# A change to a kernel

A Trainium2 kernel in raw Bass. Each change is traced through the code before it is run; then its result is given, and at the end why.

## The inputs

From the reference program:

~~~python
D_MODEL = 1024
BATCH = 1
SEQ = 512
DEPTH = 1
GRID_W = 64
CTX_LEN = 256
N_MOD = 6
DIFF_HEADS = 4
DIFF_DH = 64
DIFF_VD = 2 * DIFF_DH
ATTN_WIDTH = DIFF_HEADS * DIFF_VD
HY_WIDTH = D_MODEL - ATTN_WIDTH
HY_ORDER = 2
HY_DIRS = 2
HY_EMB_DIM = 33
HY_BANDS = (HY_EMB_DIM - 1) // 2
HY_FILTER_ORDER = 64
HY_DECAY_TARGET = 1e-2
HY_FAST_DECAY_PCT = 0.3
HY_SLOW_DECAY_PCT = 1.5
Q_COLS = DIFF_HEADS * 2 * DIFF_DH
K_COLS = Q_COLS
V_COLS = ATTN_WIDTH
HY_COLS = (HY_ORDER + 1) * HY_WIDTH
IN_COLS = Q_COLS + K_COLS + V_COLS + HY_COLS
MIX_WIDTH = ATTN_WIDTH + HY_WIDTH
D_FF = 2816
SHORT_CONV = 3
ROPE_BASE = 10000.0
QBLOCK = 128
EPS = 1e-6
F32 = jnp.float32
MEM_LEN = 256
MIX_WIDTH_2 = D_MODEL
HGRN_WIDTH = MIX_WIDTH_2 // 2
MLSTM_WIDTH = MIX_WIDTH_2 - HGRN_WIDTH
HGRN_HEADS = 4
HGRN_HEAD_DIM = HGRN_WIDTH // HGRN_HEADS
MLSTM_HEADS = 4
MLSTM_HEAD_DIM = MLSTM_WIDTH // MLSTM_HEADS
CONV_WIDTH = 5
XATTN_HEADS = 4
XATTN_HEAD_DIM = D_MODEL // XATTN_HEADS
CHUNK = 64
def setup_inputs(seed=0):
    out = dict(first_inputs(seed))
    for name, value in second_inputs(seed + 1).items():
        if name != "x":
            out[name + "_2"] = value
    return out
def setup_inputs(seed=0):
    import zlib
    import numpy as np
    out = dict(_drawn_inputs(seed))
    spreads = {}
    factors = {'norm_mix': 8.0,
     'norm_ffn': 8.0,
     'lam_q1': 8.0,
     'lam_k1': 8.0,
     'lam_q2': 3.715,
     'lam_k2': 24.747,
     'subln': 8.0,
     'hy_conv_b': 8.0,
     'hy_freq': 8.0,
     'hy_norm': 8.0,
     'ffn_conv_b': 8.0,
     'norm_xattn_2': 8.0,
     'norm_mem_2': 7.825,
     'hgrn_norm_2': 2.779,
     'mlstm_conv_b_2': 8.0,
     'mlstm_norm_2': 3.15,
     'norm_mlp_2': 6.518}
    for name, (base, spread) in spreads.items():
        noise = np.random.default_rng([zlib.crc32(name.encode()), seed]).standard_normal(out[name].shape)
        drawn = base * np.exp(spread * noise) if base else spread * noise
        out[name] = __import__('jax').numpy.asarray(drawn.astype(out[name].dtype))
    for name, factor in factors.items():
        out[name] = (out[name] * factor).astype(out[name].dtype)
    return out
~~~

## The kernel

This version passes the check below. Parts that the changes do not touch are left out, as marked.

~~~python
import math
from contextlib import ExitStack
import concourse.bass as bass
from concourse import mybir
import numpy as np
F32 = mybir.dt.float32
I32 = mybir.dt.int32
ALU = mybir.AluOpType
ACT = mybir.ActivationFunctionType
AX = mybir.AxisListType.X
P = 128
D = 1024
L = 512
CTX = 256
MEM = 256
KD = D // P
NT = L // P
HEADS = 4
DH = 64
KEYS = CTX + L
FFT = KEYS // P
HW = 512
HC = HW // P
# ... lines 24 to 41 left out
PCOL = {}
# ... lines 43 to 48 left out
NCON = 0
for _n, _w in CONSTS:
# ... lines 51 to 82 stand in the diff
            j += [f"norm_o_{(n - 3) // NT}"]
    for o in range(2):
# ... lines 85 to 92 stand in the diff
    j += ["norm_ffn"]
# ... lines 94 to 101 left out
    for n, kind in enumerate(slabs2):
# ... lines 103 to 154 left out
    return out
# ... lines 156 to 164 stand in the diff
        s += [("up", n, f"up_{4 * n + 3}") for n in range(a, a + FFH[half] // 2)]
# ... lines 166 to 170 left out
    s += [("xo", n, f"out3_{4 * n + 3}") for n in range(2)]
# ... lines 172 to 183 stand in the diff
def norm_plan():
# ... lines 185 to 205 left out
    dft_z = np.concatenate([np.cos(arg), -np.sin(arg)], axis=1).astype(f32)
    arg = turns(odd, half, 4 * L)
    idft = (np.concatenate([np.cos(arg), -np.sin(arg)]) / L).astype(f32)
    times = np.linspace(0.0, 1.0, L, dtype=f32)[taps]
    return {"dft_k": dft_k, "dft_z": dft_z, "idft_y": idft, "neg_taps": np.ascontiguousarray(-times.reshape(NT, P).T)}
def two_blocks(nc, io, out_dram):
    tables = {n: nc.inline_tensor(v, name="table_" + n).ap() for n, v in transform_tables().items()}
    jobs = job_plan()
    slabs, slab_list = slab_plan()
    norms = norm_plan()
# ... lines 216 to 218 left out
    with ExitStack() as ctx:
        def sb(name, shape, dt=F32):
            return ctx.enter_context(nc.sbuf_tensor(name, shape, dt))
        sems = {}
        def sem(name):
            if name not in sems:
                sems[name] = ctx.enter_context(nc.semaphore(name))
            return sems[name]
# ... lines 227 to 230 left out
        arena = sb("arena", [P, TILES, 512])
        arena_at = nc.sbuf_base - 4 * TILES * 512
        par = sb("params", [P, NPAR])
        con = sb("consts", [P, NCON])
        ones = sb("ones", [P, P])
        masks = sb("level_masks", [P, len(LEVELS), P], mybir.dt.uint8)
        silu = sb("silu_c", [P, KD, 2])
        mod = sb("mod", [P, 48, 2])
        gain_x = sb("gain_x", [P, KD])
# ... lines 240 to 242 left out
        lam = sb("lam", [P, 4])
        stat = sb("softmax_stats", [P, 2, 16])
        refs = sb("hgrn_refs", [P, 4, 16])
# ... lines 246 to 251 stand in the diff
            return arena[:, a:a + n, :]
        def parts(name, a, n):
            return nc.alloc_sbuf_tensor_at(name, [P, n, 512], R32, offset=arena_at + 4 * 512 * a)[:]
        def tile(a):
            return arena[:, a, :]
# ... lines 257 to 262 left out
        def cc(name):
# ... lines 264 to 270 stand in the diff
        ctxT = words(8, KD * CTX).rearrange("p (k t) -> p k t", k=KD)
        Kre = [tiles(16 + 9 * o, 4) for o in range(2)]
        Kim = [tiles(20 + 9 * o, 4) for o in range(2)]
# ... lines 274 to 280 stand in the diff
        hc = words(52, KD * CTX).rearrange("p (k t) -> p k t", k=KD)
# ... lines 282 to 288 stand in the diff
        Y = tiles(70, 8)
        sin_u, sin_n = tile(70), tile(71)
        hT = [tile(72), tile(73), tile(74)]
        dec = [tile(75), tile(76)]
# ... lines 293 to 295 left out
        cos, sin = tile(82), tile(83)
# ... lines 297 to 299 left out
        lam_in = words(80, 4 * DH).rearrange("p (a d) -> p a d", a=4)
# ... lines 301 to 309 stand in the diff
        xn, xn_lo, xn_hi = tiles(48, 8), parts("xn_lo", 48, 8), parts("xn_hi", 58, 8)
# ... lines 311 to 357 left out
        rstd_ready, normed = sem("rstd_ready"), sem("normed")
        def full(eng, name):
            eng.wait_ge(psum_full, jobs[name] + 1)
            return PS[jobs[name] % 8]
        def done(eng, name):
            eng.wait_ge(psum_full, jobs[name] + 1)
        def free(ins, name):
            ins.then_inc(psum_free[jobs[name] % 8], 1)
        def evicted(eng, name):
            eng.wait_ge(psum_free[jobs[name] % 8], jobs[name] // 8 + 1)
        def conditions(s):
            return 2 if s < 4 else 1
        def loaded(eng, name):
            eng.wait_ge(sem("ld_" + name), 16)
# ... lines 372 to 377 left out
        def high(kind, n):
# ... lines 379 to 385 stand in the diff
        for name, k, n in sq_list:
# ... lines 387 to 398 left out
        def _(sp):
            def load(dst, src, name):
                sp.dma_start(dst, src).then_inc(sem("ld_" + name), 16)
# ... lines 402 to 411 left out
            def put(s, dst, src):
                h = dst.shape[1] // 2
                for a, b in ((0, h), (h, dst.shape[1])):
                    sp.dma_start(dst[:, a:b], src[:, a:b]).then_inc(w_landed[s % 2], 16)
            def slab(kind, n, w, c0):
                s = slabs[kind, n][0]
# ... lines 418 to 427 stand in the diff
            load(tiles(82, 2), io["rope"].rearrange("(a p) t -> p a t", p=P), "rope")
# ... lines 429 to 431 left out
            slab("q", 0, io["w_in"], 0)
# ... lines 433 to 447 stand in the diff
            def up_slab(s, n):
                k = k8(s).rearrange("p k (a c) -> p k a c", a=2)
                for a in range(2):
                    src = up_v[:, :, a, 256 * n:256 * n + 256] if isinstance(n, int) else up_v[:, :, a, bass.ds(256 * n, 256)]
                    sp.dma_start(k[:, :, a, :], src).then_inc(w_landed[s % 2], 16)
# ... lines 453 to 499 left out
        def _(pe):
            mm = nc.tensor.matmul
            nxt = [0]
            def open_bank(name):
                n = jobs[name]
                if n >= 8:
                    pe.wait_ge(psum_free[n % 8], n // 8)
                return PS[n % 8]
            def begin(name):
                assert jobs[name] == nxt[0], (name, jobs[name], nxt[0])
                return open_bank(name)
            def end(ins):
                ins.then_inc(psum_full, 1)
                nxt[0] += 1
            def landed(kind, n):
                s = slabs[kind, n][0]
                pe.wait_ge(w_landed[s % 2], 32 * (s // 2 + 1))
                return W[:, s % 2, :].rearrange("p (k c) -> p k c", k=KD)
# ... lines 518 to 532 left out
            def product(name, w, m, rhs, width=L, kk=KD):
                ps = begin(name)
                for k in range(kk):
                    ins = mm(ps[:, 0:width], w[:, k, P * m:P * m + P], rhs[:, k, 0:width], start=k == 0, stop=k == kk - 1)
                end(ins)
            def split_slab(kind, n):
                pe.wait_ge(w_lo, 2 * split_no[kind, n] + 2)
                s, _, end_ = slab_halves(kind, n)[1]
                k = end_ // 256 if kind == "down" else KD
                return [w[:, 0:end_].rearrange("p (k c) -> p k c", k=k) for w in (high(kind, n), W_lo[:, s, :])]
# ... lines 543 to 555 left out
            def split_product(name, w, m, op, x2, width=L, order=range(KD)):
                ps = begin(name)
                c = slice(P * m, P * m + P)
                for n, k in enumerate(order):
                    operand(op, k)
                    ins = mm3(ps[:, 0:width], w[0][:, k, c], w[1][:, k, c], x2[0][:, k, 0:width], x2[1][:, k, 0:width],
                              n == 0, n == KD - 1)
                end(ins)
# ... lines 564 to 576 left out
            def first_products(kind, op, x2, width=L, middle=None, at=KD):
                w = split_slab(kind, 0)
                hi, lo = (lambda k, m, w_=w_: w_[:, k, P * m:P * m + P] for w_ in w)
# ... lines 580 to 593 stand in the diff
            loaded(pe, "w123")
            ps = begin("h1")
            end(mm(ps[0:64, :], w123[0:33, 0:64], posT[0:33, :].rearrange("p (i e) -> p e i", e=2), start=True, stop=True))
            for n in (1, 2):
# ... lines 598 to 605 stand in the diff
                for t in range(NT):
                    for d in range(2):
# ... lines 608 to 616 stand in the diff
                for parity in range(2):
                    ps = begin(f"K{'EO'[parity]}{c}_{o}_{m}")
# ... lines 619 to 646 stand in the diff
                    rotate("q")
                ps = begin(f"v_{t}")
                op, hi, lo, a = ("hc", hc_hi, hc_lo, P * t) if t < 2 else ("hx1", hx1_hi, hx1_lo, P * (t - 2))
                for k in range(KD):
# ... lines 651 to 656 stand in the diff
                    ps = begin(f"wt_{h}_{t}_{n}")
# ... lines 658 to 661 left out
            pe.wait_ge(sem("rope_done"), 2 * HEADS)
            for m in range(HEADS):
                evicted(pe, f"kc_{m}")
            for n in range(HEADS * NT + 3):
# ... lines 666 to 672 left out
# ... lines 673 to 686 stand in the diff
# ... lines 687 to 696 left out
            for o in range(2):
# ... lines 698 to 706 left out
                for m in range(HC):
                    for d, c in enumerate(("Zre", "Zim")):
# ... lines 709 to 712 left out
# ... lines 713 to 720 stand in the diff
# ... lines 721 to 1009 left out
        def _(act):
            A = nc.scalar.activation
            def copy(out, name, src):
                full(act, name)
                free(A(out, src, ACT.Copy), name)
            def log_exp_tables():
                act.preload_act_table_set("natural_log_exp_and_others")
            def split_w(kind, n):
                s = slabs[kind, n][0]
                act.wait_ge(w_landed[s % 2], 32 * (s // 2 + 1))
                for s_, a, b in slab_halves(kind, n):
                    A(high(kind, n)[:, a:b], W[:, s_, a:b], ACT.Copy).then_inc(w_hi, 1)
            def split_x(dst, src, bias=None):
                f = ACT.Copy if bias is None else ACT.Identity
                A(dst, src, f, **({} if bias is None else {"bias": bias})).then_inc(x_hi, 1)
            def norm_squares(name, src, width=L, before=None):
# ... lines 1026 to 1029 left out
                for k in range(n):
# ... lines 1031 to 1042 left out
                    A(dst[:, 0:width], src(k), ACT.Square).then_inc(sq_ready, 1)
            def norm_factor(name, width=L, features=D):
                first = norms[name][0]
                ps = full(act, name)
                if first:
                    act.wait_ge(normed, first)
                free(A(rstd[:, 0:width], ps[:, 0:width], ACT.Ln, scale=1.0 / features, bias=eps[:]), name)
                evicted(act, name)
                A(rstd[:, 0:width], rstd[:, 0:width], ACT.Exp, scale=-0.5).then_inc(rstd_ready, 1)
# ... lines 1052 to 1096 stand in the diff
                    if n:
                        act.wait_ge(sem("rope_done"), m + 1)
                    free(A(raw[:, m, :], ps[:], ACT.Copy), f"{c}_{m}")
            heads_out("k", 0)
            for m in range(HEADS):
# ... lines 1102 to 1113 stand in the diff
                        done(act, f"o_{h - 1}")
                    copy(wT[n][:, :, P * t:P * t + P], f"wt_{h}_{t}_{n}",
# ... lines 1116 to 1123 stand in the diff
                st = stat[:, n % 2, :]
                for m in (1, 0):
                    if m == 0 and n >= 2:
                        done(act, f"wt_{(n - 2) // NT}_{(n - 2) % NT}_1")
                    for e in range(2):
                        name = f"s_{h}_{t}_{m}_{e}"
                        ps = full(act, name)
                        A(abuf[n % 2][:, m, 384 * e:384 * e + 384], ps[:, 0:384], ACT.Exp, bias=st[:, 6 + m:7 + m],
                          scale=DH ** -0.5, accum_out=st[:, 8 + 2 * m + e:9 + 2 * m + e]).then_inc(
                              psum_free[jobs[name] % 8], 1)
            for n in range(HEADS * NT + 3):
                if n < HEADS * NT:
                    attention_exp(n)
# ... lines 1137 to 1143 stand in the diff
                        act.wait_ge(normed, norms[f"norm_o_{h - 1}"][0] + 1)
# ... lines 1145 to 1158 left out
            norm_stat("norm_hy", lambda k: u[:, k, :], features=HW, before=lambda k: act.wait_ge(sem("z_done"), HC + k + 1))
# ... lines 1160 to 1206 left out
                    gelu_tiles(half, 2, u_, None if u_ < last - 1 else ("down", 4 * half))
# ... lines 1208 to 1472 left out
        def _(dve):
# ... lines 1474 to 1481 left out
            def normalise(name, src, gain, dst, width=L, before=None):
                first, n = norms[name]
                rstd_is(name)
                for k in range(n):
                    if before:
                        before(k)
                    V.scalar_tensor_tensor(dst(k), src(k), gain(k), rstd[:, 0:width], ALU.mult, ALU.mult).then_inc(normed, 1)
            def split_w(kind, n):
                no = split_no[kind, n]
                for i, (s, a, b) in enumerate(slab_halves(kind, n)):
                    dve.wait_ge(w_hi, 2 * no + i + 1)
                    V.tensor_tensor(W_lo[:, s, a:b], W[:, s, a:b], high(kind, n)[:, a:b].bitcast(F32), ALU.subtract).then_inc(w_lo, 1)
            def split_x(name, k, lo, value, hi, shift=None):
                dve.wait_ge(x_hi, operand_no[name, k] + 1)
                if shift is None:
                    ins = V.tensor_tensor(lo, value, hi.bitcast(F32), ALU.subtract)
                else:
                    ins = V.scalar_tensor_tensor(lo, value, shift, hi.bitcast(F32), ALU.add, ALU.subtract)
                return ins.then_inc(x_lo, 1)
# ... lines 1501 to 1519 left out
            def spectrum_pair(o, c, m):
# ... lines 1521 to 1526 left out
                else:
# ... lines 1528 to 1541 stand in the diff
                    pf, pd = Psum_f[o][:, t, :], Diff_f[o][:, t, :]
                    n = 2 * (NT * o + t)
                    ps = full(dve, f_)
                    dve.wait_ge(sem("dec_ready"), n + 1)
                    V.tensor_tensor(pf, ps[:], dec[0], ALU.mult).then_inc(psum_free[jobs[f_] % 8], 1)
                    evicted(dve, f_)
                    ps = full(dve, b_)
                    dve.wait_ge(sem("dec_ready"), n + 2)
                    V.tensor_tensor(hb, ps[:], dec[1], ALU.mult).then_inc(psum_free[jobs[b_] % 8], 1)
                    evicted(dve, b_)
                    if t == 0:
                        link(V.memset(hb[0:1, :], 0.0))
# ... lines 1554 to 1606 stand in the diff
# ... lines 1607 to 1614 left out
                V.scalar_tensor_tensor(w, abuf[n % 2][:, 1, :], st[:, 14:15], w, ALU.mult, ALU.add).then_inc(sem("w_ready"), 1)
# ... lines 1616 to 1632 left out
            for n in range(HEADS * NT):
                if n + 1 < HEADS * NT:
# ... lines 1635 to 1646 stand in the diff
            for o, c, m in SPECTRA:
                evicted(dve, f"KO{c}_{o}_{m}")
            def fold(o, c):
# ... lines 1650 to 1653 left out
                V.tensor_tensor(folded[:, c, 0, :], z[:, 0:256], z[:, 511:255:-1], ALU.add).then_inc(sem("fold_done"), 1)
                V.tensor_tensor(folded[:, c, 1, :], z[:, 0:256], z[:, 511:255:-1], ALU.subtract).then_inc(sem("fold_done"), 1)
            dve.wait_ge(normed, sum(norms[f"norm_o_{HEADS - 1}"]))
            for c in range(HC):
                fold(0, c)
            for o in range(2):
                if o:
                    done(dve, "y_0_3")
                for m in range(HC):
# ... lines 1663 to 1672 left out
                    if m == HC - 1:
                        dve.wait_ge(sem("spec"), 2 * (HC * o + m + 1))
                        V.tensor_tensor(Y[:, m, :], Y[:, m, :], ta, ALU.subtract).then_inc(sem("y_last"), 1)
# ... lines 1676 to 1683 stand in the diff
# ... lines 1684 to 1697 left out
            normalise("norm_hy", lambda k: u[:, k, :], lambda k: pc("hy_norm", k), lambda k: mix[:, 4 + k, :])
# ... lines 1699 to 1705 stand in the diff
                free(V.scalar_tensor_tensor(x[:, m, :], ps[:], mod[:, 16 + m, 0:1], x[:, m, :], ALU.mult, ALU.add), f"out_{m}")
                if m % 4 == 0:
                    split_w(*(("out", 1) if m == 0 else ("up", 0)))
            link(V.scalar_tensor_tensor(gain_f[:], mod[:, 32:40, 0], 1.0, pc("norm_ffn", 0, 8), ALU.add, ALU.mult))
# ... lines 1710 to 1762 left out
                    gate_tiles(half, 2, u_, None if u_ < last - 1 else ("down", 4 * half))
# ... lines 1764 to 2074 left out
        def _(pool):
            G = nc.gpsimd
            G.memset(eps[:], EPS)
            G.memset(ones[:], 1.0).then_inc(sem("ones_ready"), 1)
            def load(dst, src, name):
                pool.dma_start(dst, src).then_inc(sem("ld_" + name), 16)
            def add_squares(name, width=L):
                first, n = norms[name]
                acc = tile(norm_acc[name])[:, 0:width]
                for k in range(1, n - 1):
                    i = first + k
                    pool.wait_ge(sq_ready, i + 1)
# ... lines 2087 to 2093 stand in the diff
                for m in range(HC - 1):
# ... lines 2095 to 2099 left out
                    G.tensor_tensor(Y[:, 4 + m, :], Y[:, 4 + m, :], tb, ALU.add).then_inc(sem("y_added"), 1)
# ... lines 2101 to 2161 left out
    con = np.zeros((P, NCON), f32)
# ... lines 2163 to 2187 left out
    delta = np.abs(np.linspace(fast, slow, 4 * HW, dtype=f32))
# ... lines 2189 to 2197 left out
    idft = np.concatenate([ire, iim]).astype(f32)
# ... lines 2199 to 2206 left out
        lo, hi = PCOL[name]
# ... lines 2208 to 2235 left out
    io = {n: nc.dram_tensor("in_" + n, v.shape, mybir.dt.from_np(v.dtype), kind="ExternalInput").ap() for n, v in arrays.items()}
# ... lines 2237 to 2240 left out
~~~

## The check

Each version is built for the chip and then run in the instruction-level simulator with its race detector on. The run must end, and the outputs must be finite and agree with the reference within bounds. A version can fail by a data race, a semaphore race, a deadlock, NaN or inf, wrong values, a read of memory that it has not written, or a refusal by the build. The simulator fills memory that was never written with NaN and refuses most reads of bytes that still belong to an earlier tile.

## Change 1, to the kernel above

~~~diff
--- before.py
+++ after.py
@@ -51,32 +51,39 @@
     CCOL[_n] = (NCON, NCON + _w)
     NCON += _w
 V_ORDER = list(range(FFT))
-HY_STEPS = [n for n in range(HEADS * NT) if n % NT != 2]
+HY_STEPS = {2: 4, 3: 5, 5: 6, 6: 7, 7: 8, 9: 9, 10: 10, 11: 11}
+STEP_MOD = {12: 8, 14: 9, 15: 10, 17: 11}
+SUMMED_MODS = (4, 5, 6, 7)
 XQ_STEPS = [3, 5, 8, 10]
 XO_SPLIT_0, XO_SPLIT_1 = 6, 15
 SPECTRA = [(o, c, m) for o in range(2) for c in ("re", "im") for m in range(2)]
-STEP_MOD = {6: 4, 10: 5, 14: 6, 17: 7}
-CONV_MOD = {(0, 1): 8, (0, 3): 9, (1, 1): 10, (1, 3): 11}
 def job_plan():
     j = []
-    j += ["h1", "h2", "mod_0", "h3", "mod_1", "norm_x"]
-    for o in range(2):
-        j += [f"h4_{o}_{t}_{d}" for t in range(NT) for d in range(2)] + [f"mod_{2 + o}"]
-    for o, c, m in SPECTRA:
+    j += ["h1", "h2", "mod_0", "h3"]
+    j += [f"h4_0_{t}_{d}" for t in range(NT) for d in range(2)] + ["modc_0", "mod_1"]
+    j += [f"h4_1_{t}_{d}" for t in range(NT) for d in range(2)] + ["modc_1", "norm_x"]
+    for n, (o, c, m) in enumerate(SPECTRA):
+        if n == 4:
+            j += ["mod_2", "mod_3"]
         j += [f"KE{c}_{o}_{m}", f"KO{c}_{o}_{m}"]
+        if n == 4:
+            j += ["modc_2", "modc_3"]
     j += ["norm_ctx"]
-    j += [f"k_{m}" for m in range(HEADS)] + [f"kc_{m}" for m in range(HEADS)] + [f"krot_{m}" for m in range(HEADS)]
-    j += [f"q_{m}" for m in range(HEADS)]
+    j += [f"k_{m}" for m in range(HEADS)] + [f"kc_{m}" for m in range(HEADS)]
+    j += ["q_0"] + [f"krot_{m}" for m in range(HEADS)] + ["q_1", "modc_4", "q_2", "q_3", "modc_5"]
     j += [f"v_{t}" for t in V_ORDER[:2]] + [f"qrot_{m}" for m in range(HEADS)] + [f"v_{t}" for t in V_ORDER[2:]]
+    j += ["modc_6"] + [f"hy_{m}" for m in range(HC)] + ["modc_7"]
     for n in range(HEADS * NT + 3):
         if n < HEADS * NT:
             j += [f"s_{n // NT}_{n % NT}_{m}_{e}" for m in (1, 0) for e in range(2)]
         if 2 <= n < HEADS * NT + 2:
             j += [f"wt_{(n - 2) // NT}_{(n - 2) % NT}_{e}" for e in range(2)]
         if n in HY_STEPS:
-            j += [f"hy_{HY_STEPS.index(n)}"]
+            j += [f"hy_{HY_STEPS[n]}"]
         if n in STEP_MOD:
             j += [f"mod_{STEP_MOD[n]}"]
+        if n - 1 in STEP_MOD:
+            j += [f"modc_{STEP_MOD[n - 1]}"]
         if n >= 2 and (n - 2) % NT == NT - 1:
             j += [f"o_{(n - 2) // NT}"]
         if n >= 3 and (n - 3) % NT == NT - 1:
@@ -85,8 +92,6 @@
         j += [f"zt_{o}_{t}" for t in range(NT)]
         for m in range(HC):
             j += [f"Zre_{o}_{m}", f"Zim_{o}_{m}"]
-            if (o, m) in CONV_MOD:
-                j += [f"mod_{CONV_MOD[o, m]}"]
         j += [f"y_{o}_{m}" for m in range(HC)]
     j += ["norm_hy"]
     j += [f"out_{m}" for m in range(KD)]
@@ -156,9 +161,8 @@
 def slab_plan():
     s = [(f"mod", n, f"mod_{n}") for n in range(4)]
     s += [("k", 0, "kc_3"), ("q", 0, "q_3"), ("v", 0, f"v_{V_ORDER[-1]}")]
-    for n in range(3):
-        s += [("hy", n, f"hy_{4 * n + 3}"), ("mod", 4 + n, f"mod_{4 + n}")]
-    s += [("mod", n, f"mod_{n}") for n in range(7, 12)]
+    s += [("hy", n, f"hy_{4 * n + 3}") for n in range(3)]
+    s += [("mod", n, f"mod_{n}") for n in range(8, 12)]
     s += [("out", n, f"out_{4 * n + 3}") for n in range(2)]
     for half in range(2):
         a = FFH[0] // 2 * half
@@ -172,12 +176,12 @@
     for q in range(MQ):
         s += [(kind, n, f"{kind}_{4 * n + 3}") for kind in ("mup", "mdown") for n in (2 * q, 2 * q + 1)]
     return {(k, n): (i, last) for i, (k, n, last) in enumerate(s)}, [x for x in s]
-SPLIT_KINDS = ("v", "q", "out", "up", "down", "out2", "xk", "xv", "xq", "xo", "mup", "mdown")
+SPLIT_KINDS = ("k", "v", "q", "out", "up", "down", "out2", "xk", "xv", "xq", "xo", "mup", "mdown")
 FB_SPLIT = 1
 IN2_SPLIT = 3
 def split_plan(slab_list):
     return {k: i for i, k in enumerate([(k, n) for k, n, _ in slab_list
-                                        if k in SPLIT_KINDS or (k == "in2" and n < IN2_SPLIT)])}
+                                        if k in SPLIT_KINDS or (k == "in2" and n < IN2_SPLIT) or (k, n) == ("hy", 0)])}
 def operand_plan():
     rest = [(n, k) for n in ("hx1", "hc", "mix", "ffn", "hx", "mix2", "mem", "xa", "ao", "mlp") for k in range(KD)]
     return {k: i for i, k in enumerate(rest)}
@@ -246,6 +250,7 @@
         eps = sb("eps", [P, 1])
         neg_taps = sb("neg_taps", [P, NT])
         pool_note = sb("pool_note", [P, 1])
+        mod_note = sb("mod_note", [P, 1])
         rstd = sb("rstd", [P, 512])
         PS = [ctx.enter_context(nc.psum_tensor(f"bank{b}", [P, 512], F32)) for b in range(8)]
         def tiles(a, n):
@@ -264,7 +269,7 @@
             a, b = CCOL[name]
             return con[:, a:b]
         ident = cc("ident")
-        Kdft = tiles(0, 4)
+        Kdft = tiles(12, 4)
         Zdft = words(4, 2 * 1024).rearrange("p (t f) -> p t f", t=2)
         Bdft = words(8, 8 * 256).rearrange("p (f t) -> p f t", f=8)
         folded = words(12, 4 * 512).rearrange("p (c d t) -> p c d t", c=HC, d=2)
@@ -274,7 +279,10 @@
         u = tiles(34, 12)
         Psum_f = [tiles(34, 4), tiles(42, 4)]
         Diff_f = [tiles(38, 4), tiles(52, 4)]
-        raw, rot_a, rot_b = tiles(34, 4), tiles(38, 4), tiles(42, 4)
+        raw = tiles(34, 4)
+        rot_a, rot_b = [tile(38), tile(39)], [tile(42), tile(43)]
+        mod_ring = [tile(a) for a in (40, 41, 44, 45)]
+        mod_acc = mod_row = [tile(24), tile(33)]
         w4 = words(46, 2048)
         kall = words(46, HEADS * KEYS).rearrange("p (m t) -> p m t", m=HEADS)
         qT = tiles(52, 4)
@@ -282,7 +290,7 @@
         delta = words(56, 2048)
         vall = tiles(56, 6)
         posT, w123 = tile(60), tile(61)
-        xin = tiles(62, 8)
+        xin = tiles(0, 8)
         zt = tiles(56, 4)
         mix = tiles(62, 8)
         hx1 = tiles(70, 8)
@@ -301,9 +309,9 @@
         lam_prod = words(81, 2 * DH).rearrange("p (a d) -> p a d", a=2)
         x = tiles(70, 8)
         W_hi = parts("weights_hi", 0, 16).rearrange("p (s a) c -> p s (a c)", s=2)
-        W_hi_in = {"v": parts("weights_hi_v", 0, 8).rearrange("p a c -> p (a c)"),
-                   "q": parts("weights_hi_q", 62, 8).rearrange("p a c -> p (a c)")}
-        hx1_lo, hx1_hi = parts("hx1_lo", 70, 8), parts("hx1_hi", 8, 8)
+        W_hi_in = {kind: parts("weights_hi_" + kind, a, 8).rearrange("p a c -> p (a c)")
+                   for kind, a in (("k", 62), ("q", 8), ("v", 62), ("hy", 8))}
+        hx1_lo, hx1_hi = parts("hx1_lo", 70, 8), parts("hx1_hi", 0, 8)
         hc_lo, hc_hi = (parts(n, a, 4).rearrange("p a c -> p (a c)").rearrange("p (k t) -> p k t", k=KD)
                         for n, a in (("hc_lo", 52), ("hc_hi", 78)))
         mix_lo, mix_hi = parts("mix_lo", 62, 8), parts("mix_hi", 46, 8)
@@ -379,7 +387,7 @@
             if kind in W_hi_in:
                 return W_hi_in[kind]
             return W_hi_in2[n % 2] if kind == "in2" else W_hi[:, slabs[kind, n][0] % 2, :]
-        norm_acc = {"norm_hy": 60, "norm_ffn": 80, "norm_mid": 80, "norm_mem": 83, "norm_xa": 83, "norm_mlp": 83, "norm_fin": 83}
+        norm_acc = {"norm_x": 50, "norm_ctx": 51, "norm_hy": 60, "norm_ffn": 80, "norm_mid": 80, "norm_mem": 83, "norm_xa": 83, "norm_mlp": 83, "norm_fin": 83}
         norm_names = list(norms)
         sq_list = [(name, k, n) for name, (first, n) in norms.items() for k in range(n)]
         sq_count, c_ = [], {True: 0, False: 0}
@@ -418,10 +426,10 @@
                 slot_free(s)
                 put(s, k8(s), rows(w, c0, 512))
             slab("mod", 0, io["w_mod"], 0)
+            load(w4[0:64, :], io["hy_w4"], "w4")
+            load(delta, io["delta"].partition_broadcast(P), "delta")
             load(xin, io["xT"].rearrange("(k p) t -> p k t", p=P), "x")
             slab("mod", 1, io["w_mod"], 512)
-            load(w4[0:64, :], io["hy_w4"], "w4")
-            load(delta, io["delta"].partition_broadcast(P), "delta")
             load(Kdft, tables["dft_k"].rearrange("(t p) f -> p t f", p=P), "dft_k")
             load(lam_in, io["lam"].partition_broadcast(P).rearrange("p (a d) -> p a d", a=4), "lam")
             load(ctxT, io["ctxT"].rearrange("(k p) t -> p k t", p=P), "ctx")
@@ -433,15 +441,12 @@
             slab("v", 0, io["w_in"], 1024)
             for n in range(3):
                 slab("hy", n, io["w_in"], 1536 + 512 * n)
-                if n == 0:
-                    done(sp, f"v_{V_ORDER[-1]}")
-                    load(Zdft, tables["dft_z"].rearrange("(t p) f -> p t f", p=P), "dft_z")
-                slab("mod", 4 + n, io["w_mod"], 512 * (4 + n))
-            for n in range(7, 12):
+            sp.wait_ge(sem("hx1_whole"), KD)
+            load(Zdft, tables["dft_z"].rearrange("(t p) f -> p t f", p=P), "dft_z")
+            for n in range(8, 12):
                 slab("mod", n, io["w_mod"], 512 * n)
-                if n == 7:
-                    done(sp, f"wt_{HEADS - 1}_{NT - 1}_1")
-                    load(Bdft, tables["idft_y"].rearrange("(f p) t -> p f t", p=P), "idft")
+            done(sp, f"wt_{HEADS - 1}_{NT - 1}_1")
+            load(Bdft, tables["idft_y"].rearrange("(f p) t -> p f t", p=P), "idft")
             for n in range(2):
                 slab("out", n, io["w_out"], 512 * n)
             up_v = io["ffn_w_up"].rearrange("(k p) (a c) -> p k a c", p=P, a=2)
@@ -580,14 +585,25 @@
                 together([open_bank(f"{kind}_{m}") for m in range(4)], hi, lo, x2,
                          lambda k: pe.wait_ge(x_hi, operand_no[op, k] + 1), lambda k: operand(op, k), end, middle, at, width)
             def modulation(s):
-                n = conditions(s)
                 if s == 0:
                     pe.wait_ge(sem("silu_ready"), 1)
                 w = landed("mod", s)
                 ps = begin(f"mod_{s}")
-                for m in range(4):
-                    for k in range(KD):
-                        ins = mm(ps[:, 2 * m:2 * m + n], w[:, k, P * m:P * m + P], silu[:, k, 0:n], start=k == 0, stop=k == KD - 1)
+                for k in range(KD):
+                    ins = mm(ps[0:2, :], silu[:, k, :], w[:, k, :], start=k == 0, stop=k == KD - 1)
+                end(ins)
+            def modulation_columns(s):
+                ps = begin(f"modc_{s}")
+                if s in SUMMED_MODS:
+                    pe.wait_ge(sem("mod_summed"), s - SUMMED_MODS[0] + 1)
+                    for m in range(4):
+                        ins = mm(ps[:, 2 * m:2 * m + 1], mod_acc[s % 2][:, P * m:P * m + P], ones[:, 0:1], start=True, stop=True)
+                else:
+                    if s == 0:
+                        loaded(pe, "con")
+                    evicted(pe, f"mod_{s}")
+                    for m in range(4):
+                        ins = nc.tensor.transpose(ps[:, 2 * m:2 * m + 2], mod_row[s % 2][0:2, P * m:P * m + P], ident[0:2, 0:2])
                 end(ins)
             pe.wait_ge(sem("ones_ready"), 1)
             loaded(pe, "pos")
@@ -598,8 +614,8 @@
                 pe.wait_ge(sem("sin_done"), n)
                 ps = begin(f"h{n + 1}")
                 end(mm(ps[0:64, :], w123[0:64, 64 * n:64 * n + 64], hT[n - 1][0:64, :], start=True, stop=True))
-                modulation(n - 1)
-            norm_sum("norm_x")
+                if n == 1:
+                    modulation(0)
             pe.wait_ge(sem("sin_done"), 3)
             loaded(pe, "w4")
             for o in range(2):
@@ -608,9 +624,15 @@
                         ps = begin(f"h4_{o}_{t}_{d}")
                         end(mm(ps[:], hT[2][0:64, P * t:P * t + P], w4[0:64, 512 * (2 * o + d):512 * (2 * o + d) + 512],
                                start=True, stop=True))
-                modulation(2 + o)
+                modulation_columns(o)
+                if o == 0:
+                    modulation(1)
+            norm_sum("norm_x")
             loaded(pe, "dft_k")
-            for o, c, m in SPECTRA:
+            for n, (o, c, m) in enumerate(SPECTRA):
+                if n == 4:
+                    modulation(2)
+                    modulation(3)
                 pe.wait_ge(sem("filter_ready"), NT * (o + 1))
                 src = (Psum_f if c == "re" else Diff_f)[o]
                 f0 = (256 if c == "im" else 0) + P * m
@@ -619,28 +641,26 @@
                     for t in range(2):
                         ins = mm(ps[:], Kdft[:, 2 * parity + t, f0:f0 + P], src[:, 2 * parity + t, :], start=t == 0, stop=t == 1)
                     end(ins)
+                if n == 4:
+                    modulation_columns(2)
+                    modulation_columns(3)
             norm_sum("norm_ctx", CTX)
-            w = landed("k", 0)
-            loaded(pe, "con")
-            banks = [open_bank(f"k_{m}") for m in range(HEADS)]
-            for k in range(KD):
-                pe.wait_ge(sem("shifted"), k + 1)
-                for m, ps in enumerate(banks):
-                    ins = mm(ps[:], w[:, k, P * m:P * m + P], hx1[:, k, :], start=k == 0, stop=k == KD - 1)
-                    if k == KD - 1:
-                        end(ins)
-            pe.wait_ge(sem("shifted"), 2 * KD)
+            first_products("k", "hx1", (hx1_hi, hx1_lo))
+            w = split_slab("k", 0)
             for m in range(HEADS):
-                product(f"kc_{m}", w, m, hc, CTX)
+                split_product(f"kc_{m}", w, m, "hc", (hc_hi, hc_lo), CTX)
             def rotate(c):
                 for m in range(HEADS):
                     evicted(pe, f"{c}_{m}")
                     ps = begin(f"{c}rot_{m}")
                     end(mm(ps[:], cc("swap"), raw[:, m, :], start=True, stop=True))
-            rotate("k")
             w = split_slab("q", 0)
             for m in range(HEADS):
                 split_product(f"q_{m}", w, m, "hx1", (hx1_hi, hx1_lo))
+                if m == 0:
+                    rotate("k")
+                elif m % 2:
+                    modulation_columns(4 + m // 2)
             w = split_slab("v", 0)
             for n, t in enumerate(V_ORDER):
                 if n == 2:
@@ -651,6 +671,11 @@
                     operand(op, k)
                     ins = mm3(ps[:], hi[:, k, a:a + P], lo[:, k, a:a + P], w[0][:, k, :], w[1][:, k, :], k == 0, k == KD - 1)
                 end(ins)
+            modulation_columns(6)
+            w = split_slab("hy", 0)
+            for m in range(HC):
+                split_product(f"hy_{m}", w, m, "hx1", (hx1_hi, hx1_lo))
+            modulation_columns(7)
             def weights_T(h, t):
                 pe.wait_ge(sem("w_ready"), NT * h + t + 1)
                 for n in range(2):
@@ -673,14 +698,16 @@
                 if 2 <= n < HEADS * NT + 2:
                     weights_T(*divmod(n - 2, NT))
                 if n in HY_STEPS:
-                    m = HY_STEPS.index(n)
-                    if m == 0:
+                    m = HY_STEPS[n]
+                    if m == HC:
                         pe.wait_ge(sem("hx1_whole"), KD)
                     if m % 4 == 0:
                         w_hy = landed("hy", m // 4)
                     product(f"hy_{m}", w_hy, m % 4, hx1)
                 if n in STEP_MOD:
                     modulation(STEP_MOD[n])
+                if n - 1 in STEP_MOD:
+                    modulation_columns(STEP_MOD[n - 1])
                 if n >= 2 and (n - 2) % NT == NT - 1:
                     h = (n - 2) // NT
                     for t in range(NT):
@@ -713,8 +740,6 @@
                         for t in range(2):
                             ins = mm(ps[:], Zdft[:, t, f0:f0 + P], zt[:, 2 * d + t, :], start=t == 0, stop=t == 1)
                         end(ins)
-                    if (o, m) in CONV_MOD:
-                        modulation(CONV_MOD[o, m])
                 loaded(pe, "idft")
                 for c in range(HC):
                     ps = begin(f"y_{o}_{c}")
@@ -1052,45 +1077,59 @@
             def norm_stat(name, src, width=L, features=D, before=None):
                 norm_squares(name, src, width, before)
                 norm_factor(name, width, features)
-            def shift(name, chunk, which, dst):
-                first, n = norms[name]
-                for k in range(KD):
-                    act.wait_ge(normed, first + k + 1)
-                    A(dst(k), dst(k), ACT.Identity, bias=mod[:, 8 * chunk + k, which:which + 1]).then_inc(sem("shifted"), 1)
             loaded(act, "par")
             act.wait_ge(sem("ones_ready"), 1)
             A(silu[:].rearrange("p k c -> p (k c)"), pc("cc", 0, 16), ACT.Silu).then_inc(sem("silu_ready"), 1)
             for n in range(3):
-                if n == 2:
-                    loaded(act, "x")
-                    norm_squares("norm_x", lambda k: xin[:, k, :])
                 act.wait_ge(sem("sin_arg"), n + 1)
                 A(hT[n][0:64, :], sin_u[0:64, :], ACT.Sin).then_inc(sem("sin_done"), 1)
+            def mod_rows_out(s):
+                if s in (2, 3, 8, 9):
+                    done(act, f"modc_{s - 2}")
+                copy(mod_row[s % 2][0:2, :], f"mod_{s}", PS[jobs[f"mod_{s}"] % 8][0:2, :])
             log_exp_tables()
-            norm_factor("norm_x")
+            mod_rows_out(0)
             loaded(act, "delta")
             loaded(act, "neg_taps")
-            for i in range(16):
-                o, t, d = i // 8, i // 2 % 4, i % 2
-                if i >= 2:
-                    evicted(act, f"h4_{(i - 2) // 8}_{(i - 2) // 2 % 4}_{d}")
-                A(dec[i % 2], delta[:, 512 * (2 * o + d):512 * (2 * o + d) + 512], ACT.Exp,
-                  scale=neg_taps[:, t:t + 1]).then_inc(sem("dec_ready"), 1)
-            for o, c, m in SPECTRA:
+            def decays(o):
+                for i in range(8 * o, 8 * o + 8):
+                    t, d = i // 2 % 4, i % 2
+                    if i >= 2:
+                        evicted(act, f"h4_{(i - 2) // 8}_{(i - 2) // 2 % 4}_{d}")
+                    A(dec[i % 2], delta[:, 512 * (2 * o + d):512 * (2 * o + d) + 512], ACT.Exp,
+                      scale=neg_taps[:, t:t + 1]).then_inc(sem("dec_ready"), 1)
+            def spectrum_out(o, c, m):
                 dst = (Kre if c == "re" else Kim)[o]
                 copy(dst[:, m, :], f"KE{c}_{o}_{m}", PS[jobs[f"KE{c}_{o}_{m}"] % 8][:])
-            act.wait_ge(sem("lam_sum"), 1)
-            A(lam[:, 0:2], lam[:, 0:2], ACT.Exp).then_inc(sem("lam_exp"), 1)
+            decays(0)
+            loaded(act, "x")
+            norm_squares("norm_x", lambda k: xin[:, k, :])
+            mod_rows_out(1)
+            decays(1)
+            norm_factor("norm_x")
             loaded(act, "ctx")
             norm_squares("norm_ctx", lambda k: ctxT[:, k, :], CTX)
-            shift("norm_x", 0, 0, lambda k: hx1[:, k, :])
+            for n, (o, c, m) in enumerate(SPECTRA[:5]):
+                if n == 4:
+                    mod_rows_out(2)
+                    act.wait_ge(sem("lam_sum"), 1)
+                    A(lam[:, 0:2], lam[:, 0:2], ACT.Exp).then_inc(sem("lam_exp"), 1)
+                    mod_rows_out(3)
+                spectrum_out(o, c, m)
+            split_w("k", 0)
+            for n, (o, c, m) in enumerate(SPECTRA[5:]):
+                spectrum_out(o, c, m)
+                for k in range(2 * n, 2 * n + 2):
+                    act.wait_ge(normed, norms["norm_x"][0] + k + 1)
+                    split_x(hx1_hi[:, k, :], hx1[:, k, :], mod[:, k, 0:1])
+            for k in range(6, KD):
+                act.wait_ge(normed, norms["norm_x"][0] + k + 1)
+                split_x(hx1_hi[:, k, :], hx1[:, k, :], mod[:, k, 0:1])
             norm_factor("norm_ctx", CTX)
-            shift("norm_ctx", 0, 1, lambda k: hc[:, k, :])
+            for k in range(KD):
+                act.wait_ge(normed, norms["norm_ctx"][0] + k + 1)
+                split_x(hc_hi[:, k, :], hc[:, k, :], mod[:, k, 1:2])
             split_w("q", 0)
-            for n, (hi, whole) in enumerate(((hx1_hi, hx1), (hc_hi, hc))):
-                for k in range(KD):
-                    act.wait_ge(sem("shifted"), KD * n + k + 1)
-                    split_x(hi[:, k, :], whole[:, k, :])
             def heads_out(c, n):
                 for m in range(HEADS):
                     ps = full(act, f"{c}_{m}")
@@ -1102,12 +1141,15 @@
                 copy(kall[:, m, 0:CTX], f"kc_{m}", PS[jobs[f"kc_{m}"] % 8][:, 0:CTX])
             split_w("v", 0)
             heads_out("q", 1)
+            split_w("hy", 0)
             for t in V_ORDER:
                 copy(vall[:, t, :], f"v_{t}", PS[jobs[f"v_{t}"] % 8][:])
             act.wait_ge(sem("rope_done"), 2 * HEADS)
             def hyena_mid(m):
                 ps = full(act, f"hy_{m}")
                 A(u[:, m, :], ps[:], ACT.Identity, scale=pc("hy_conv_w", 12 + m), bias=pc("hy_conv_b", m)).then_inc(sem("hy_mid"), 1)
+            for m in range(HC):
+                hyena_mid(m)
             def weights_out(h, t):
                 for n in range(2):
                     if h:
@@ -1116,8 +1158,6 @@
                          PS[jobs[f"wt_{h}_{t}_{n}"] % 8][:, 0:384].rearrange("p (j t) -> p j t", j=3))
             def attention_exp(n):
                 h, t = divmod(n, NT)
-                if n == 0:
-                    act.wait_ge(sem("hx1_whole"), KD)
                 act.wait_ge(sem("smax"), n + 1)
                 if n >= 2:
                     act.wait_ge(sem("w_ready"), n - 1)
@@ -1137,7 +1177,9 @@
                 if 2 <= n < HEADS * NT + 2:
                     weights_out(*divmod(n - 2, NT))
                 if n in HY_STEPS:
-                    hyena_mid(HY_STEPS.index(n))
+                    hyena_mid(HY_STEPS[n])
+                if n in STEP_MOD:
+                    mod_rows_out(STEP_MOD[n])
                 if n >= 3 and (n - 3) % NT == NT - 1:
                     h = (n - 3) // NT
                     if h:
@@ -1528,14 +1570,29 @@
                     V.tensor_tensor(k[:, 2 + m, :], ps[:], k[:, m, :], ALU.subtract)
                 free(V.tensor_tensor(k[:, m, :], k[:, m, :], ps[:], ALU.add), name)
             def mod_column(s):
-                ps = full(dve, f"mod_{s}")
-                n = conditions(s)
+                ps = full(dve, f"modc_{s}")
+                n = 2 if s < 4 else 1
                 b = pc("b_mod", 4 * s, 4).unsqueeze(2).to_broadcast([P, 4, n])
-                free(V.tensor_tensor(mod[:, 4 * s:4 * s + 4, 0:n], ps[:, 0:8].rearrange("p (m c) -> p m c", c=2)[:, :, 0:n], b, ALU.add), f"mod_{s}")
+                free(V.tensor_tensor(mod[:, 4 * s:4 * s + 4, 0:n], ps[:, 0:8].rearrange("p (m c) -> p m c", c=2)[:, :, 0:n], b, ALU.add), f"modc_{s}")
+            def mod_products(s, rows_):
+                acc = mod_acc[s % 2]
+                for k in rows_:
+                    i = KD * (s - SUMMED_MODS[0]) + k
+                    dve.wait_ge(sem(f"ld_mod_row{i % 4}"), 16 * (i // 4 + 1))
+                    row = mod_ring[i % 4]
+                    g = silu[:, k, 0:1]
+                    if k == 0:
+                        done(dve, f"modc_{s - 2}")
+                        V.tensor_scalar(acc, row, g, None, ALU.mult).then_inc(sem("mod_added"), 1)
+                    else:
+                        dve.wait_ge(sem("mod_added"), i)
+                        ins = V.scalar_tensor_tensor(acc, row, g, acc, ALU.mult, ALU.add)
+                        ins.then_inc(sem("mod_added"), 1)
+                    if k == KD - 1:
+                        dve.wait_ge(sem("mod_added"), i + 1)
+                        V.tensor_copy(mod_note[:], eps[:]).then_inc(sem("mod_summed"), 1)
             for n in range(3):
                 sine_argument(n)
-                if n:
-                    mod_column(n - 1)
             for o in range(2):
                 for t in range(NT):
                     f_, b_ = f"h4_{o}_{t}_0", f"h4_{o}_{t}_1"
@@ -1554,53 +1611,68 @@
                     link(V.tensor_tensor(pd, pf, hb, ALU.subtract))
                     V.tensor_tensor(pf, pf, hb, ALU.add).then_inc(sem("filter_ready"), 1)
                     dve.wait_ge(sem("filter_ready"), NT * o + t + 1)
-                mod_column(2 + o)
+                mod_column(o)
             loaded(dve, "lam")
             link(V.tensor_tensor(lam_prod, lam_in[:, 0:4:2, :], lam_in[:, 1:4:2, :], ALU.mult))
             V.tensor_reduce(lam[:, 0:2], lam_prod, AX, ALU.add).then_inc(sem("lam_sum"), 1)
+            dve.wait_ge(sem("silu_ready"), 1)
+            for pair in SPECTRA[:5]:
+                spectrum_pair(*pair)
+            for n in (2, 3):
+                mod_column(n)
             for n in range(4):
-                evicted(dve, f"mod_{n}")
+                evicted(dve, f"modc_{n}")
             link(V.scalar_tensor_tensor(gain_x[:], mod[:, 8:16, 0], 1.0, pc("norm_mix", 0, 8), ALU.add, ALU.mult))
             link(V.scalar_tensor_tensor(gain_c[:], mod[:, 8:16, 1], 1.0, pc("norm_mix", 0, 8), ALU.add, ALU.mult))
-            for pair in SPECTRA[:4]:
+            normalise("norm_x", lambda k: xin[:, k, :], lambda k: gain_x[:, k:k + 1], lambda k: hx1[:, k, :])
+            for pair in SPECTRA[5:]:
                 spectrum_pair(*pair)
-            normalise("norm_x", lambda k: xin[:, k, :], lambda k: gain_x[:, k:k + 1], lambda k: hx1[:, k, :])
-            for pair in SPECTRA[4:]:
-                spectrum_pair(*pair)
-            done(dve, "KOim_1_1")
+            split_w("k", 0)
+            for k in range(KD):
+                split_x("hx1", k, hx1_lo[:, k, :], hx1[:, k, :], hx1_hi[:, k, :], mod[:, k, 0:1])
             normalise("norm_ctx", lambda k: ctxT[:, k, :], lambda k: gain_c[:, k:k + 1], lambda k: hc[:, k, :], CTX)
+            for k in range(KD):
+                split_x("hc", k, hc_lo[:, k, :], hc[:, k, :], hc_hi[:, k, :], mod[:, k, 1:2])
             dve.wait_ge(sem("lam_exp"), 1)
             link(V.tensor_tensor(lam[:, 3:4], lam[:, 1:2], lam[:, 0:1], ALU.subtract))
             link(V.tensor_scalar(lam[:, 2:3], lam[:, 3:4], -LAM_INIT, None, ALU.add))
             link(V.tensor_scalar(subln[:], pc("subln"), 1.0 - LAM_INIT, None, ALU.mult))
             loaded(dve, "rope")
             split_w("q", 0)
-            done(dve, f"k_{HEADS - 1}")
-            for k in range(KD):
-                split_x("hx1", k, hx1_lo[:, k, :], hx1[:, k, :], hx1_hi[:, k, :])
             def rope(c, dst, n):
                 for m in range(HEADS):
                     evicted(dve, f"{c}_{m}")
-                    V.tensor_tensor(rot_a[:, m, :], raw[:, m, :], cos, ALU.mult).then_inc(sem("rope_a"), 1)
+                    a_, b_ = rot_a[m % 2], rot_b[m % 2]
+                    if m >= 2:
+                        dve.wait_ge(sem("rope_done"), n + m - 1)
+                    V.tensor_tensor(a_, raw[:, m, :], cos, ALU.mult).then_inc(sem("rope_a"), 1)
                     ps = full(dve, f"{c}rot_{m}")
-                    free(V.tensor_tensor(rot_b[:, m, :], ps[:], sin, ALU.mult), f"{c}rot_{m}")
+                    free(V.tensor_tensor(b_, ps[:], sin, ALU.mult), f"{c}rot_{m}")
                     dve.wait_ge(sem("rope_a"), n + m + 1)
                     evicted(dve, f"{c}rot_{m}")
-                    V.tensor_tensor(dst(m), rot_a[:, m, :], rot_b[:, m, :], ALU.add).then_inc(sem("rope_done"), 1)
+                    V.tensor_tensor(dst(m), a_, b_, ALU.add).then_inc(sem("rope_done"), 1)
+            mod_products(4, range(KD))
             rope("k", lambda m: kall[:, m, CTX:KEYS], 0)
-            done(dve, f"kc_{HEADS - 1}")
-            for k in range(KD):
-                split_x("hc", k, hc_lo[:, k, :], hc[:, k, :], hc_hi[:, k, :])
+            mod_products(5, range(KD))
             split_w("v", 0)
+            mod_column(4)
+            mod_products(6, range(KD))
             dve.wait_ge(sem("rope_done"), HEADS)
             done(dve, "v_1")
+            mod_column(5)
             rope("q", lambda m: qT[:, m, :], HEADS)
+            split_w("hy", 0)
+            mod_products(7, range(KD))
+            mod_column(6)
             def hyena_taps(m):
                 dve.wait_ge(sem("hy_mid"), m + 1)
                 ps = full(dve, f"hy_{m}")
                 w = [pc("hy_conv_w", 12 * i + m) for i in (0, 2)]
                 link(V.scalar_tensor_tensor(u[:, m, 1:L], ps[:, 0:L - 1], w[0], u[:, m, 1:L], ALU.mult, ALU.add))
                 free(V.scalar_tensor_tensor(u[:, m, 0:L - 1], ps[:, 1:L], w[1], u[:, m, 0:L - 1], ALU.mult, ALU.add), f"hy_{m}")
+            for m in range(HC):
+                hyena_taps(m)
+            mod_column(7)
             def combine(h, t):
                 n = NT * h + t
                 st = stat[:, n % 2, :]
@@ -1635,12 +1707,13 @@
                     score_max(n + 1)
                 combine(*divmod(n, NT))
                 if n in HY_STEPS:
-                    hyena_taps(HY_STEPS.index(n))
-                if n in STEP_MOD:
-                    mod_column(STEP_MOD[n])
+                    hyena_taps(HY_STEPS[n])
+                if n - 1 in STEP_MOD:
+                    mod_column(STEP_MOD[n - 1])
                 if n >= NT and n % NT == 2:
                     head_norm(n // NT - 1)
-            mod_column(7)
+            mod_column(10)
+            mod_column(11)
             head_norm(HEADS - 1)
             for m in range(3 * HC):
                 evicted(dve, f"hy_{m}")
@@ -1676,8 +1749,6 @@
                         evicted(dve, re)
                         evicted(dve, im)
                         V.tensor_tensor(Y[:, 4 + m, :], Y[:, 4 + m, :], tb, ALU.add).then_inc(sem("y_last"), 1)
-                    if (o, m) in CONV_MOD:
-                        mod_column(CONV_MOD[o, m])
                 if o == 0:
                     for h in range(HEADS):
                         head_split(h)
@@ -1699,7 +1770,7 @@
             for k in range(4, KD):
                 head_split(k)
             for s in range(4, 12):
-                evicted(dve, f"mod_{s}")
+                evicted(dve, f"modc_{s}")
             loaded(dve, "x2")
             for m in range(KD):
                 ps = full(dve, f"out_{m}")
@@ -2087,7 +2158,16 @@
                     if k > 1:
                         pool.wait_ge(sq_added, sq_count[i] - 1)
                     G.tensor_tensor(acc, acc, sq[i % 2][:, 0:width], ALU.add).then_inc(sq_added, 1)
-            done(pool, f"v_{V_ORDER[-1]}")
+            add_squares("norm_x")
+            add_squares("norm_ctx", CTX)
+            done(pool, "KOim_1_1")
+            for i in range(KD * len(SUMMED_MODS)):
+                s, k = divmod(i, KD)
+                s += SUMMED_MODS[0]
+                if i >= 4:
+                    pool.wait_ge(sem("mod_added"), i - 3)
+                pool.dma_start(mod_ring[i % 4], io["w_mod"][P * k:P * k + P, 512 * s:512 * s + 512]).then_inc(sem(f"ld_mod_row{i % 4}"), 16)
+            done(pool, "hy_3")
             for k in range(KD):
                 G.tensor_tensor(hx1[:, k, :], hx1_lo[:, k, :].bitcast(F32), hx1_hi[:, k, :].bitcast(F32), ALU.add).then_inc(sem("hx1_whole"), 1)
             def spectrum_sums(o):
~~~

### Trace

1. Hunks in order.
   - Plan tables: `HY_STEPS` becomes a dict. `STEP_MOD` holds 8..11 at steps 12, 14, 15, 17. `SUMMED_MODS` is 4..7. `job_plan` gains `modc_*` jobs and moves `hy_0..3` before attention.
   - `slab_plan`: `mod` 4..7 leave. `SPLIT_KINDS` gains `k`, and `hy` 0 is split too.
   - Tiles: `mod_note` is new, `Kdft` moves to 12-15, `rot_a` to 38-39, `rot_b` to 42-43, `mod_ring` is 40, 41, 44, 45, `mod_acc`/`mod_row` are 24 and 33, `xin` is 0-7, `hx1_hi` is 0-7, high weights sit at 62-69 (k, v) and 8-15 (q, hy), and `norm_acc` gains tiles 50 and 51.
   - SP: load order changes, and `Zdft` waits on `hx1_whole`.
   - PE: row modulation, column transposes or ones-products, and split products for k, kc and hy 0.
   - ACT: `shift` is removed, `mod_rows_out` and the biased `split_x` are added, and the `hx1_whole` wait at n == 0 goes.
   - DVE: `mod_products`, two-slot rope, new order. Pool: two `add_squares`, a row ring of 32 DMAs.

2. Job numbers. h1, h2, mod_0, h3 are 0-3; h4_0 is 4-11, modc_0 12, mod_1 13, h4_1 14-21, modc_1 22, norm_x 23, four spectra 24-31, mod_2 32, mod_3 33, the fifth pair 34-35, modc_2 36, modc_3 37, three pairs 38-43, norm_ctx 44, k 45-48, kc 49-52, q_0 53, krot 54-57, q_1 58, modc_4 59, q_2 60, q_3 61, modc_5 62, v_0 63, v_1 64, qrot 65-68, v 69-72, modc_6 73, hy 74-77, modc_7 78. The PE code emits exactly this order, so `assert jobs[name] == nxt[0]` holds there.

3. Does the start deadlock? PE modc_0 waits `evicted(pe, "mod_0")`, met by ACT `mod_rows_out(0)`, which follows only the three sines. Bank 4 for job 12 needs h4_0_0_0 freed by DVE, whose decays come from ACT `decays(0)`. Job 21 needs mod_1 freed; ACT does that before `decays(1)`. `norm_squares("norm_x")` sits between, and its intermediate squares are now taken by Pool, so PE reaching norm_x late does not block it. The load line of `con` is left out; the earlier wait on it cannot be judged further.

4. Middle deadlock test. ACT takes KE of pairs 0-3, then mod_2, then `lam_sum`, which DVE posts before its spectra, then mod_3 and KE of pair 4. PE issues 32, 33, 34, 35, 36 with the same needs. DVE frees pairs 0-4, then columns 2 and 3, then normalises. Job 44 needs modc_2 free, which holds. Job 61 (q_3) needs q_0 evicted: ACT `heads_out("q", 1)` waits `rope_done` 1, DVE `rope("k")` needs krot_0 at job 54, before 61. Job 62 needs `mod_summed` 2, given by `mod_products(5)` after rope k. Job 70 needs modc_5 freed, and `mod_column(5)` precedes `rope("q")`. No cycle.

5. Attention. modc_9 is issued at n=15 and DVE takes it at n=15; modc_11 is issued at n=18, the last trip of 19, and DVE takes it after its loop but before `head_norm(3)`, while norm_o_3 follows modc_11 on PE. Bank distance: modc_11 reuses modc_9's bank, freed at n=15. mod_9 reuses modc_8's, freed at n=13. norm_o_0 reuses o_0's bank at distance eight, the same distance as when n=6 carried mod_4. hy_8 reuses hy_7's, freed in DVE's n=6. All closed.

6. Ring. Pool fills slot i%4 after `mod_added >= i-3`, meaning use i-4 has finished: for i=4 the wait is 1, for i=31 it is 28. DVE waits `16 * (i // 4 + 1)` on a semaphore per slot, one DMA in flight each, so the Trainium skill's DMA warning about two transfers sharing a semaphore is respected. The first fill waits `done(pool, "KOim_1_1")`, so Psum_f and Diff_f in 40-45 are dead. `u[:, 6]` (tile 40) is written after hy_6, behind modc_7 on PE, which waited `mod_summed` 4.

7. Tiles 24 and 33. K spectra take 16-23 and 25-32. mod_2's copy waits modc_0; `mod_products(4)` waits modc_2, 6 waits modc_4, and mod_8's copy waits modc_6. For mod_10, no `done` stands, but full of mod_10 implies modc_8 (step 13), since the Trainium skill on TensorE says matmuls complete in program order. Same for mod_11 and modc_9.

8. `xin` and `hx1_hi` share 0-7. ACT writes hi tile k after `normed` first+k+1, so DVE has read xin[k]; its own squares were consumed for rstd before. In-place `hx1_lo` waits `x_hi`, and the bias now appears in both halves: hi = round(v+b), lo = (v+b)-hi. `hx1_whole` sums them correctly.

9. `Kdft` 12-15 and ctxT 8-11 against q's high part: ACT reaches `split_w("q")` after norm_ctx full (job 44, past all spectra) and all norm_ctx `normed`. hy's high part overwrites q's after q_3 full. v's overwrites k's after kc_3 full. `hc` over Diff_f[1]: the last `spectrum_pair` already waited for KOim_1_1, so the removed `done` is covered.

10. The removed `hx1_whole` wait at ACT n == 0 guarded buffers over the old hx1_hi at 8-15. Those now hold hy's high part, and ACT has seen hy_3 full. Would `wT` or `abuf` touch 0-7, which Pool still reads? Their lines are left out; Zdft is loaded into 4-7 mid-attention, so those tiles are unused there, and 0-3 is undecided.

11. Legality. `mm(ps[0:2, :], silu[:, k, :], w[:, k, :])` has a 512-column fp32 output in one bank. Transposes are fp32, 2 by 128 against a 2 by 2 identity. The summed path writes only column 2m, and `mod_column` reads `0:1` for s >= 4. Pool touches SBUF only. Each `start=True` group is finished before the next one in its bank starts, so cleared bits harm nothing.

12. Slabs. hy 0 is index 7, hy 1 is 8, hy 2 is 9, mod 8..11 are 10-13, out 14-15. Before out there were 18 and now 14, parity unchanged. mod 9 waits hy_11 at step 11, used at 14. Split order k, q, v, hy agrees on ACT, DVE and PE.

13. Forecast. The riskiest access is hx1_hi in 0-7 being read by Pool late; SP's `hx1_whole` wait closes the Zdft reload. Other suspicions close, leaving only unseen tile assignments. A pass is expected.

Verdict before the run: it passes the check (chance of passing: 77 in 100).

### Result

The version passed the check. It also gave the right result on a Trainium2 chip.

## Why change 1 passed

A near version read memory that it had not written, or went out of bounds:

~~~text
RuntimeError: Attempt to read data for sbuf tensor arena (id: 8) accessed memory that's potentially conflicting with
  - weights_hi_k_51 (line 258, 
~~~

From that version to this one:

~~~diff
--- before.py
+++ after.py
@@ -52,6 +52,6 @@
     NCON += _w
 V_ORDER = list(range(FFT))
-HY_STEPS = {2: 4, 3: 5, 5: 6, 6: 7, 7: 8, 9: 9, 10: 10, 12: 11}
-STEP_MOD = {8: 8, 11: 10, 14: 9, 17: 11}
+HY_STEPS = {2: 4, 3: 5, 5: 6, 6: 7, 7: 8, 9: 9, 10: 10, 11: 11}
+STEP_MOD = {12: 8, 14: 9, 15: 10, 17: 11}
 SUMMED_MODS = (4, 5, 6, 7)
 XQ_STEPS = [3, 5, 8, 10]
@@ -65,8 +65,9 @@
     for n, (o, c, m) in enumerate(SPECTRA):
         if n == 4:
-            j += ["mod_2", "norm_ctx", "mod_3"]
+            j += ["mod_2", "mod_3"]
         j += [f"KE{c}_{o}_{m}", f"KO{c}_{o}_{m}"]
         if n == 4:
             j += ["modc_2", "modc_3"]
+    j += ["norm_ctx"]
     j += [f"k_{m}" for m in range(HEADS)] + [f"kc_{m}" for m in range(HEADS)]
     j += ["q_0"] + [f"krot_{m}" for m in range(HEADS)] + ["q_1", "modc_4", "q_2", "q_3", "modc_5"]
@@ -290,5 +291,5 @@
         vall = tiles(56, 6)
         posT, w123 = tile(60), tile(61)
-        xin = tiles(62, 8)
+        xin = tiles(0, 8)
         zt = tiles(56, 4)
         mix = tiles(62, 8)
@@ -632,5 +633,4 @@
                 if n == 4:
                     modulation(2)
-                    norm_sum("norm_ctx", CTX)
                     modulation(3)
                 pe.wait_ge(sem("filter_ready"), NT * (o + 1))
@@ -645,4 +645,5 @@
                     modulation_columns(2)
                     modulation_columns(3)
+            norm_sum("norm_ctx", CTX)
             first_products("k", "hx1", (hx1_hi, hx1_lo))
             w = split_slab("k", 0)
@@ -1712,4 +1713,5 @@
                 if n >= NT and n % NT == 2:
                     head_norm(n // NT - 1)
+            mod_column(10)
             mod_column(11)
             head_norm(HEADS - 1)
~~~

The easiest break is the early high copy of the k weights. `W_hi_in` puts it at tiles 62-69, and ACT runs `split_w("k", 0)` right after the fifth spectrum, waiting only on `w_landed`. DVE reads `xin` in `normalise("norm_x", ...)` only after `mod_column(2)` and `mod_column(3)`. No `normed` wait stands before that ACT copy.

With `xin = tiles(0, 8)` the two share no tile. What does reuse 0-7 is `hx1_hi`. ACT writes its tile k only after `act.wait_ge(normed, norms["norm_x"][0] + k + 1)`, when DVE has finished reading `xin` tile k.

The near version had `xin = tiles(62, 8)`, exactly the k copy's tiles. Its message refuses a read of `arena` that conflicts with `weights_hi_k_51`. The reader is likely the `normalise` instruction taking `xin`, as the message does not name it. The `norm_ctx` and step-table hunks neither move this memory nor add a wait between the two. The rule comes from the code (no order between writer and reader) and from the message.

The trace in hindsight. The forecast was right. Step 8 decided most: it moved `xin` to 0-7 and closed the reuse by `hx1_hi` with the `normed` wait. The trace never compared `split_w("k", 0)` at 62-69 with the late read of `xin`, the place where the near version failed. Step 9 compares the k copy only with the v copy, and step 13 names the later Pool read as the riskiest.

The job numbers, bank distances, ring waits and slab indices recount as written.

Step 3 rested on left-out lines for the `con` load, and step 10 for tiles 0-3. The pass settles both in the simulator, and the chip's right result agrees.

To carry over. When a change moves a weight copy earlier on one engine, list the tiles it writes and find, for each other view of those tiles, the wait that puts the last read on another engine before the copy, or the address that keeps them apart.
